# A change to a kernel

A Trainium2 kernel in raw Bass. Each change is traced through the code before it is run; then its result is given, and at the end why.

## The inputs

From the reference program:

~~~python
D_MODEL = 1024
BATCH = 1
SEQ = 512
DEPTH = 2
CHUNK = 64
N_MIXERS = 4
HEAD_DIM = 64
ROT_DIM = HEAD_DIM // 4
ROPE_THETA = 500000.0
NORM_EPS = 1e-6
QBLK = 128
NEG_INF = -1e30
A_HEADS = D_MODEL // HEAD_DIM
A_KV_HEADS = 4
WINDOW = 128
WIN_CHUNKS = WINDOW // CHUNK
B_HEADS = D_MODEL // (2 * HEAD_DIM)
C_HEADS = D_MODEL // HEAD_DIM
C_LOOKBACK = 8
MAX_REL = 256
D_HEADS = D_MODEL // HEAD_DIM
D_KV_HEADS = 4
IDX_HEADS = 8
IDX_DIM = 64
TOPK_MAX = 256
D_FF = 2816
CONV_W = 3
A_IN = (A_HEADS + 2 * A_KV_HEADS) * HEAD_DIM
B_IN = 3 * B_HEADS * 2 * HEAD_DIM
C_IN = 3 * C_HEADS * HEAD_DIM
D_IN = (D_HEADS + 2 * D_KV_HEADS) * HEAD_DIM + IDX_HEADS * IDX_DIM + IDX_DIM + IDX_HEADS
kernel_name = 'hybrid_chunk_causal_interleaved_trunk'
_drawn_inputs = setup_inputs
def setup_inputs(seed: int = 0) -> dict:
    key = jax.random.key(seed)
    ks = iter(jax.random.split(key, 32))
    f32 = jnp.float32
    def w(shape, fan_in):
        return jax.random.normal(next(ks), shape, f32) * fan_in ** -0.5
    def gain(shape):
        return 1.0 + 0.02 * jax.random.normal(next(ks), shape, f32)
    def small(shape, sc):
        return sc * jax.random.normal(next(ks), shape, f32)
    na, nb, nc, nd = (_n_layers_of(i) for i in range(N_MIXERS))
    x = jax.random.normal(next(ks), (BATCH, SEQ, D_MODEL), f32)
    offset = jax.random.randint(next(ks), (BATCH, 1), 0, 4096, dtype=jnp.int32)
    positions = (offset + jnp.arange(SEQ, dtype=jnp.int32)[None, :]).astype(jnp.int32)
    return {
        'x': x,
        'positions': positions,
        'attn_norm': gain((DEPTH, D_MODEL)),
        'ffn_norm': gain((DEPTH, D_MODEL)),
        'ffn_w_up': w((DEPTH, D_MODEL, 2 * D_FF), D_MODEL),
        'ffn_conv_w': w((DEPTH, CONV_W, D_FF), CONV_W),
        'ffn_conv_b': small((DEPTH, D_FF), 0.02),
        'ffn_w_down': w((DEPTH, D_FF, D_MODEL), D_FF),
        'a_w_in': w((na, D_MODEL, A_IN), D_MODEL),
        'a_sinks': small((na, A_HEADS), 0.5),
        'a_w_out': w((na, A_HEADS * HEAD_DIM, D_MODEL), A_HEADS * HEAD_DIM),
        'b_w_in': w((nb, D_MODEL, B_IN), D_MODEL),
        'b_lam_q1': small((nb, HEAD_DIM), 0.1),
        'b_lam_k1': small((nb, HEAD_DIM), 0.1),
        'b_lam_q2': small((nb, HEAD_DIM), 0.1),
        'b_lam_k2': small((nb, HEAD_DIM), 0.1),
        'b_subln': gain((nb, 2 * HEAD_DIM)),
        'b_w_out': w((nb, B_HEADS * 2 * HEAD_DIM, D_MODEL), B_HEADS * 2 * HEAD_DIM),
        'c_w_in': w((nc, D_MODEL, C_IN), D_MODEL),
        'c_rel_bias': small((nc, C_HEADS, 2 * MAX_REL + 1), 0.1),
        'c_w_out': w((nc, C_HEADS * HEAD_DIM, D_MODEL), C_HEADS * HEAD_DIM),
        'd_w_in': w((nd, D_MODEL, D_IN), D_MODEL),
        'd_idx_knorm': gain((nd, IDX_DIM)),
        'd_w_out': w((nd, D_HEADS * HEAD_DIM, D_MODEL), D_HEADS * HEAD_DIM),
        'final_norm': gain((D_MODEL,)),
    }
def setup_inputs(seed=0):
    import zlib
    import numpy as np
    out = dict(_drawn_inputs(seed))
    spreads = {}
    factors = {'attn_norm': 2.726,
     'ffn_conv_b': 3.625,
     'a_sinks': 64.0,
     'b_lam_q2': 190.151,
     'b_subln': 49.122,
     'final_norm': 23.215}
    for name, (base, spread) in spreads.items():
        noise = np.random.default_rng([zlib.crc32(name.encode()), seed]).standard_normal(out[name].shape)
        drawn = base * np.exp(spread * noise) if base else spread * noise
        out[name] = __import__('jax').numpy.asarray(drawn.astype(out[name].dtype))
    for name, factor in factors.items():
        out[name] = (out[name] * factor).astype(out[name].dtype)
    return out
~~~

## The kernel

This version passes the check below. Parts that the changes do not touch are left out, as marked.

~~~python
from contextlib import ExitStack
from itertools import chain
import math
import concourse.bass as bass
from concourse import mybir
P = 128
T = 512
NT = T // P
D = 1024
KC = D // P
HD = 64
UW = 384
# ... lines 13 to 16 left out
NEG = -1e30
SCALE = HD ** -0.5
THETA, ROT = 500000.0, HD // 4
HALF = ROT // 2
LAMBDA_INIT = 0.8 - 0.6 * math.exp(-0.3 * 1)
TWO_PI_PARTS = (6.28125, 0.0019350051879882812, 3.019916050561733e-07)
# ... lines 23 to 35 stand in the diff
    _landed += 16 * _dmas * (_n // 2)
    _parts += _cut * _n
ORDER = list(PHASES)
PER_UNIT_B = 3 + 4 * 4
R_CONVW, R_CONVB, R_ATTN, R_FFN, R_SUBLN, R_ALL = 0, 66, 88, 96, 104, 105
CONSTS = 1 + HALF + 4 + 10
# ... lines 42 to 49 left out
class Chain:
    def __init__(self, eng, sem):
        self.eng, self.sem, self.base, self.k = eng, sem, 0, 0
    def link(self, ins):
        ins.then_inc(self.sem, 1)
        self.k += 1
        self.eng.wait_ge(self.sem, self.base + self.k)
# ... lines 57 to 65 left out
def trunk(nc, x, positions, attn_norm, ffn_norm, ffn_w_up, ffn_conv_w, ffn_conv_b, ffn_w_down,
# ... lines 67 to 69 left out
    with ctx:
# ... lines 71 to 75 left out
        ones_d = sb("ones_d", [P, P])
# ... lines 77 to 83 left out
        w_hi = sb("w_hi", [P, 2, KC * UW], F32R)
        w_lo = sb("w_lo", [P, 2, KC * UW], F32R)
        xT = sb("xT", [P, KC, T])
        raw = sb("raw", [P, 2, KC * UW])
        htmp = sb("htmp", [P, 2, T])
        sq = sb("sq", [P, 2, T])
        rstd = sb("rstd", [P, T])
        vecs = sb("vecs", [P, 240])
        vecT = vecs[:, 0:2 * R_ALL].rearrange("p (l r) -> p l r", l=2)
        rstd_tok, lam_s = vecs[:, 2 * R_ALL:2 * R_ALL + 4], vecs[:, 2 * R_ALL + 4:2 * R_ALL + 8]
        eps, neglam, gainB = (vecs[:, 2 * R_ALL + i:2 * R_ALL + i + 1] for i in (8, 9, 10))
        nsink = sb("nsink", [P, UA * 4])
# ... lines 96 to 104 left out
        with ExitStack() as st:
            ot_hi = sb("ot_hi", [P, KC, T], F32R, st)
            ot_lo = sb("ot_lo", [P, KC, T], F32R, st)
            qk = sb("qk", [P, NT, UW], F32, st)
# ... lines 109 to 124 left out
        with ExitStack() as st:
            x_tok = sb("x_tok", [P, NT, D], F32, st)
# ... lines 127 to 133 left out
            ang = sb("ang", [P, NT, HALF], F32, st)
            turns = sb("turns", [P, NT, HALF], F32, st)
            angneg = sb("angneg", [P, NT, HALF], F32, st)
            lam = sb("lam", [P, 4, HD], F32, st)
            sink_in = sb("sink_in", [P, UA * 4], F32, st)
# ... lines 139 to 146 stand in the diff
        vec_landed = sem("vec_landed")
        sink_landed = sem("sink_landed")
        lam_landed = sem("lam_landed")
        pos_landed = sem("pos_landed")
        raw_landed = [sem("raw_landed0"), sem("raw_landed1")]
        hi_done = sem("hi_done")
        lo_done = sem("lo_done")
# ... lines 154 to 166 left out
        x_ready = sem("x_ready")
# ... lines 168 to 177 left out
        vlo_done = sem("vlo_done")
# ... lines 179 to 185 left out
        plo_done = sem("plo_done")
        s_done = sem("s_done")
        nb_done = sem("nb_done")
        exp_done = sem("exp_done")
# ... lines 190 to 195 left out
        oln_done = sem("oln_done")
        orstd_done = sem("orstd_done")
        otmp_done = sem("otmp_done")
        oproj_done = sem("oproj_done")
# ... lines 200 to 217 left out
        def qk_bank(u, c):
            return (TB, 2, 3)[c] if isinstance(u, int) and u == 0 else TB
        def pj(u, t):
            return t if isinstance(u, int) and u == 0 else PJ[t % 2]
        def values(kind, dst, s, t, bank):
            src = ps[:, bank, 2 * P:UW]
# ... lines 224 to 232 left out
        def outputs_a(dst, u, t, e):
            rows = slice(e * HD, (e + 1) * HD)
            src = ps[:, OBK, :].rearrange("p (j e c q) -> p e c j q", j=2, e=2, c=2)
# ... lines 236 to 243 left out
        def shifted(kept, tensor, u, half):
            rows = slice(half * HD, (half + 1) * HD)
# ... lines 246 to 248 left out
            return tensor[:, 0:2, :].rearrange("p c t -> p (c t)").rearrange("p (g c q) -> p g c q", g=2 * NT, c=2)
        block = ctx.enter_context(nc.Block())
        def first(ph):
            return PHASES[ph][0]
        def n_blocks(ph):
# ... lines 254 to 261 stand in the diff
            n = parts(ph)
            return i * n + (PHASES[ph][6] + (n if c is None else c + 1))
        def turn_of(ph, i, c):
            return (c + 2) % 4 if ph == "attnB" and isinstance(i, int) and i == 0 else c
        UNIT0 = {"A": 0, "B": UA}
        QFILLS = {"A": 3, "B": 2}
        FILL0 = {"A": 0, "B": UA * 3}
        NORM = {"A": 0, "F0": 1, "B": 2, "F1": 3}
        PHASE = {"A": "attnA", "B": "attnB"}
        def fill_no(kind, u, c):
            return u * QFILLS[kind] + (FILL0[kind] + c + 1)
        def tile_no(kind, u, t):
            return u * NT + (NT * UNIT0[kind] + t + 1)
        def layer(ph):
            return 0 if first(ph) < first("attnB") else 1
        def wait_used(eng, ph, i):
            l = layer(ph)
# ... lines 279 to 285 stand in the diff
                eng.wait_ge(down_done, KC * (l + 1))
            else:
                eng.wait_ge(down_used, i + ((FB - 1) * l + 1))
        @block.sync
        def _(sp):
            xv = x.rearrange("b (t p) d -> p (b t) d", p=P)
            sp.dma_start(pos_i[:, :], positions.rearrange("b (t p) -> (b t) p", p=P))\
              .then_inc(pos_landed, 16)
            sp.dma_start(grow[:, :], attn_norm[0].rearrange("(k p) -> k p", p=P))\
              .then_inc(gain_landed, 16)
            for t in range(NT):
                sp.dma_start(x_tok[:, t, :], xv[:, t, :]).then_inc(x_landed[t], 16)
            def load_attn(ph, s, i, chunks, signal):
                w, qw, kvw = (a_w_in, 256, 64) if ph == "attnA" else (b_w_in, P, P)
                wv = w[0].rearrange("(k p) n -> p k n", p=P)
                rv = raw[:, s, :].rearrange("p (k n) -> p k n", k=KC)
                sp.dma_start(rv[:, chunks, 0:qw], wv[:, chunks, bass.ds(i * qw, qw)]).then_inc(signal, 16)
                for side in range(2):
                    at = qw + side * kvw
                    sp.dma_start(rv[:, chunks, at:at + kvw],
                                 wv[:, chunks, bass.ds(i * kvw + (D if side == 0 else v_at(ph)), kvw)])\
                      .then_inc(signal, 16)
            def load(ph, s, turn, wait):
                i = 2 * turn + s
                if wait == "own":
                    sp.wait_ge(lo_done, part_done(ph, i - 2))
                elif wait == "before":
                    q = ORDER[ORDER.index(ph) - 1]
                    sp.wait_ge(lo_done, part_done(q, n_blocks(q) - 2 + s))
                if ph[:4] == "attn":
                    load_attn(ph, s, i, slice(0, KC), raw_landed[s])
# ... lines 317 to 324 stand in the diff
                    rv = raw[:, s, 0:cols(ph)].rearrange("p (k g n) -> p k g n", k=KC, g=2)
                    for g in range(2):
                        sp.dma_start(rv[:, :, g, :], wv[:, :, bass.ds(i * P + g * F, P)])\
                          .then_inc(raw_landed[s], 16)
                else:
                    wv = ffn_w_down[int(ph[4])].rearrange("(f p) n -> p f n", p=P)
                    sp.dma_start(raw[:, s, 0:D], wv[:, bass.ds(i, 1), :])\
                      .then_inc(raw_landed[s], 16)
            def v_at(ph):
                return D + 256 if ph == "attnA" else 2 * D
            def vectors(l):
                n = CONVW * FB
                sp.dma_start(vrow[R_CONVW:R_CONVW + n, l, :],
                             ffn_conv_w[l].rearrange("c (f p) -> (c f) p", p=P)).then_inc(vec_landed, 16)
                sp.dma_start(vrow[R_CONVB:R_CONVB + FB, l, :],
                             ffn_conv_b[l].rearrange("(f p) -> f p", p=P)).then_inc(vec_landed, 16)
                sp.dma_start(vrow[R_ATTN:R_ATTN + KC, l, :],
                             attn_norm[l].rearrange("(f p) -> f p", p=P)).then_inc(vec_landed, 16)
                sp.dma_start(vrow[R_FFN:R_FFN + KC, l, :],
                             ffn_norm[l].rearrange("(f p) -> f p", p=P)).then_inc(vec_landed, 16)
            load_attn("attnA", 0, 0, slice(0, KC // 2), half_landed)
            load_attn("attnA", 0, 0, slice(KC // 2, KC), raw_landed[0])
            load("attnA", 1, 0, None)
            vectors(0)
            vectors(1)
            sp.dma_start(vrow[R_SUBLN:R_SUBLN + 1, 1, :], b_subln).then_inc(vec_landed, 16)
            sp.dma_start(sink_in[:, :], a_sinks.partition_broadcast(P)).then_inc(sink_landed, 16)
            for i, v in enumerate((b_lam_q1, b_lam_k1, b_lam_q2, b_lam_k2)):
                sp.dma_start(lam[:, i, :], v.partition_broadcast(P)).then_inc(lam_landed, 16)
            for ph in ORDER:
# ... lines 355 to 357 left out
                if ph == "up1":
                    sp.wait_ge(olo_done, NT * UA + UB)
                    sp.dma_start(gain_end.rearrange("p a b -> p (a b)"), final_norm.partition_broadcast(P))\
# ... lines 361 to 364 left out
                else:
                    with sp.Fori(1, n_blocks(ph) // 2) as r:
# ... lines 367 to 369 left out
            half = D // 2
            for b in range(2 * NT):
                sp.wait_ge(y_out, b + 1)
                at = slice(b % 2 * half, (b % 2 + 1) * half)
                sp.dma_start(ov[:, b // 2, at], x_tok[:, b // 2, at]).then_inc(stored, 16)
            sp.wait_ge(stored, 16 * 2 * NT)
        @block.gpsimd
        def _(pool):
# ... lines 378 to 383 left out
            pool.memset(ones_d[:, :], 1.0 / D).then_inc(const_done, 1)
            pool.memset(eps[:, :], EPS).then_inc(const_done, 1)
# ... lines 386 to 395 left out
            def low(ph, s, i):
                n = cols(ph) // parts(ph)
                for c in range(parts(ph)):
                    at = slice(c * n, (c + 1) * n)
                    pool.wait_ge(hi_done, part_done(ph, i, c))
                    pool.tensor_tensor(w_lo[:, s, at], raw[:, s, at], w_hi[:, s, at].bitcast(F32),
                                       ALU.subtract).then_inc(lo_done, 1)
# ... lines 403 to 405 left out
        def _(pe):
            def hi_lo(out_, a_hi, a_lo, b_hi, b_lo, start, stop):
                pe.matmul(out_, a_lo, b_hi, start=start, stop=False)
                pe.matmul(out_, a_hi, b_lo, start=False, stop=False)
                return pe.matmul(out_, a_hi, b_hi, start=False, stop=stop)
# ... lines 411 to 430 left out
            def mean_square(norm):
                pe.wait_ge(ss_done, KC * norm)
                pe.matmul(ps[:, TB, :], ones_d[:, :], ssacc[:, :], start=True, stop=True)\
                  .then_inc(ms_done, 1)
            def mean_square_tok(norm):
                pe.wait_ge(ss_done, KC * norm)
# ... lines 437 to 440 left out
            def projection(kind, u, s, tiles):
                ph = PHASE[kind]
                wh = w_hi[:, s, :].rearrange("p (k n) -> p k n", k=KC)
                wl = w_lo[:, s, :].rearrange("p (k n) -> p k n", k=KC)
# ... lines 445 to 451 left out
                for t, kc in order:
                    tok = slice(t * P, (t + 1) * P)
                    if kc == 0 and not first_unit:
                        unit1 = isinstance(u, int) and u == 1 and t < 2
                        pe.wait_ge(vlo_done, tile0 + (t - NT + 1 if unit1 else t - 1))
                    if t == 0 and kc % 2 == 0:
                        pe.wait_ge(lo_done, part_done(ph, u, turn_of(ph, u, kc // 2)))
                    if first_unit and t == 0:
                        pe.wait_ge(hlo_done, KC * NORM[kind] + kc + 1)
# ... lines 461 to 475 left out
            def fill_qk(kind, u, c):
                if c == 0:
                    pe.wait_ge(rope_done, u + (UNIT0[kind] + 1))
                    if kind == "B" and not (isinstance(u, int) and u < 2):
                        pe.wait_ge(oln_done, u - 1)
# ... lines 481 to 505 left out
            def scores_a(u, t):
                if t == 0:
                    pe.wait_ge(tlo_done, fill_no("A", u, 2))
                if NT * u + t >= 2:
                    pe.wait_ge(plo_done, tile_no("A", u, t - 2))
                for j in range(2):
                    g = 2 * t + j
                    for m, (a, b) in enumerate(((qt_lo, qt_hi), (qt_hi, qt_lo), (qt_hi, qt_hi))):
                        for e in range(2):
                            rows = slice(e * HD, (e + 1) * HD)
# ... lines 516 to 518 left out
                    if t == 0 and j == 0:
                        for e in range(2):
                            rows = slice(e * HD, (e + 1) * HD)
# ... lines 522 to 524 left out
            def probs_a(u, t):
                pe.wait_ge(p_done, tile_no("A", u, t))
                transposes(s_bank(t), (0, 2, 1, 3), [prob[:, t % 2, k * P:(k + 1) * P] for k in range(4)])\
                    .then_inc(ptr_done, 1)
            def values_a(u, t):
                pe.wait_ge(plo_done, tile_no("A", u, t))
                if NT * u + t:
                    pe.wait_ge(olo_done, NT * u + t)
                if t == 0:
                    pe.wait_ge(vlo_done, NT * (u + 1))
# ... lines 535 to 537 left out
                for j in range(2):
                    q = slice(j * 2 * P, (j + 1) * 2 * P)
# ... lines 540 to 543 left out
                    ins = hi_lo(ps[:, OBK, q], vh, vl, pt_hi[:, 0, q], pt_lo[:, 0, q], start=True, stop=True)
                ins.then_inc(pv_done, 1)
            def unit_a(u):
                more = u + 1 < UA
                if u + 2 < UA:
                    ahead = projection("A", u + 2, u % 2, (0, 1))
# ... lines 550 to 560 stand in the diff
                scores_a(u, 2)
                run(slabs, n[1])
                probs_a(u, 1)
                run(slabs, n[2])
                values_a(u, 1)
                scores_a(u, 3)
# ... lines 567 to 587 left out
            def scores_b(u, t):
                if t == 0:
                    pe.wait_ge(tlo_done, fill_no("B", u, 1))
                pe.wait_ge(plo_done, tile_no("B", u, t - 2))
                q = slice(t * P, (t + 1) * P)
                n = (t + 1) * P
                for m, (a, b) in enumerate(((qt_lo, qt_hi), (qt_hi, qt_lo), (qt_hi, qt_hi))):
                    for e in range(2):
                        rows = slice(e * HD, (e + 1) * HD)
                        pe.matmul(ps[:, s_bank(t) + e, 0:n], a[rows, 0, q], b[rows, 1, 0:n], start=(m == 0),
                                  stop=False)
                for e in range(2):
                    rows = slice(e * HD, (e + 1) * HD)
# ... lines 601 to 603 left out
            def probs_b(u, t):
                pe.wait_ge(p_done, tile_no("B", u, t))
                transposes(s_bank(t), range(t + 1), [prob[:, t % 2, k * P:(k + 1) * P] for k in range(t + 1)])\
                    .then_inc(ptr_done, 1)
            def values_b(u, s, pair):
                t = 2 * pair + 1
                pe.wait_ge(plo_done, tile_no("B", u, t))
                if pair == 0:
                    pe.wait_ge(vlo_done, tile_no("B", u, NT - 1))
                    if not (isinstance(u, int) and u == 0):
                        pe.wait_ge(otmp_done, u)
                both = ps[:, OBK, (t - 1) * P:(t + 1) * P].rearrange("p (a q) -> p a q", a=2)
                passes = [(v, pt, k) for k in range(t) for v, pt in ((v_lo, pt_hi), (v_hi, pt_lo),
                                                                     (v_hi, pt_hi))]
                for i, (v, pt, k) in enumerate(passes):
                    ins = pe.matmul(both, v[:, s, k, :], pt[:, :, k * P:(k + 1) * P], start=(i == 0),
                                    stop=(i == len(passes) - 1))
                    if i == 0:
                        own = slice(t * P, (t + 1) * P)
                        for v, pt in ((v_lo, pt_hi), (v_hi, pt_lo), (v_hi, pt_hi)):
                            pe.matmul(ps[:, OBK, own], v[:, s, t, :], pt[:, 1, own], start=False, stop=False)
                ins.then_inc(pv_done, 2)
            def unit_b(u, s, more=True, more2=True):
# ... lines 627 to 639 stand in the diff
                run(slabs, n[1])
                probs_b(u, 1)
                run(slabs, n[2])
                values_b(u, s, 0)
                scores_b(u, 3)
# ... lines 645 to 652 left out
                    scores_b(u + 1, 0)
                probs_b(u, 3)
                run(slabs, n[7])
                values_b(u, s, 1)
                if more:
# ... lines 658 to 705 stand in the diff
            for u in range(UA):
                unit_a(u)
            def up_pair(l, r, is_first):
                ph, norm = f"up{l}", NORM["F0"] if l == 0 else NORM["F1"]
                for s in range(2):
                    pe.wait_ge(lo_done, part_done(ph, r * 2 + s))
                    if not is_first:
                        pe.wait_ge(u_done, r * 2 + (FB * l + s - 1))
# ... lines 714 to 720 stand in the diff
                    for g, kc in order:
                        if is_first and s == 0 and g == 0:
                            pe.wait_ge(hlo_done, KC * norm + kc + 1)
                        ins = hi_lo(ps[:, 2 * s + g, :], wh[:, kc, g, :], wl[:, kc, g, :],
                                    h_hi[:, kc, :], h_lo[:, kc, :], start=(kc == 0),
                                    stop=(kc == KC - 1))
                    ins.then_inc(up_done, 1)
                    if is_first and s == 0:
                        mean_square(norm)
            def down_pair(l, r, is_first, is_last):
# ... lines 731 to 738 left out
                for s, dc in order:
                    part = dc * parts(ph) // KC
                    if (s, part) not in begun:
                        pe.wait_ge(lo_done, part_done(ph, r * 2 + s, part))
# ... lines 743 to 747 left out
                    c = slice(dc * P, (dc + 1) * P)
                    ins = hi_lo(ps[:, dc, :], w_hi[:, s, c], w_lo[:, s, c],
# ... lines 750 to 753 left out
                    elif dc == (3 if is_first and s == 0 else KC - 1):
                        ins.then_inc(down_used, 1)
            def seed(t):
                for h in range(2):
                    for c in range(4):
                        pe.matmul(ps[:, 2 * t + h, c * P:(c + 1) * P], xT[:, 4 * h + c, t * P:(t + 1) * P],
                                  ident[:, :], is_transpose=True, start=(c == 0), stop=False)
            def down_tok_pair(r, is_first, is_last):
# ... lines 762 to 764 left out
                elif is_last:
# ... lines 766 to 772 left out
                for s, t in order:
                    if s not in begun:
                        pe.wait_ge(lo_done, part_done(ph, r * 2 + s))
# ... lines 776 to 780 left out
                    tok = slice(t * P, (t + 1) * P)
                    for h in range(2):
                        c = slice(h * T, (h + 1) * T)
                        ins = hi_lo(ps[:, 2 * t + h, :], u_hi[:, s, tok], u_lo[:, s, tok],
                                    w_hi[:, s, c], w_lo[:, s, c], start=False, stop=(is_last and s == 1))
# ... lines 786 to 808 left out
            with pe.Fori(1, UB // 2 - 1) as r:
                for s in range(2):
                    unit_b(r * 2 + s, s)
            unit_b(UB - 2, 0, more2=False)
            unit_b(UB - 1, 1, more=False, more2=False)
            out_projection(1)
            feed_forward(1)
        @block.scalar
        def _(act):
# ... lines 818 to 824 stand in the diff
                if c == 0 if wait is None else wait:
                    act.wait_ge(raw_landed[s], landed(ph, s, turn) if isinstance(turn, int)
                                else turn * (16 * PHASES[ph][3]) + landed(ph, s, 0))
                act.activation(w_hi[:, s, at], raw[:, s, at], ACT.Copy).then_inc(hi_done, 1)
            def high_after(ph, b, c=0):
                if b + 2 < n_blocks(ph):
                    high(ph, b % 2, b // 2 + 1, (ph, b), c)
                elif ph != ORDER[-1]:
                    high(ORDER[ORDER.index(ph) + 1], b % 2, 0, (ph, b), c)
            def high_whole(ph, b):
                for c in range(4):
                    high_after(ph, b, c)
            def gained(norm, dc, gain):
                act.wait_ge(x_ready, KC * norm + dc + 1)
                act.activation(h_hi[:, dc, :], xT[:, dc, :], ACT.Copy, scale=gain).then_inc(hhi_done, 1)
            def square(norm, dc):
                if KC * (norm - 1) + dc >= 2:
                    act.wait_ge(ss_done, KC * (norm - 1) + dc - 1)
                act.activation(sq[:, dc % 2, :], xT[:, dc, :], ACT.Square).then_inc(sq_done, 1)
            def rsqrt(norm, dst, src, scale=1.0):
                if norm != NORM["A"]:
                    act.wait_ge(ms_done, norm)
                act.activation(dst, src, ACT.Ln, bias=eps[:, :], scale=scale).then_inc(ln_done, 1)
                act.wait_ge(ln_done, norm + 1)
                act.activation(dst, dst, ACT.Exp, scale=-0.5).then_inc(rstd_done, 1)
            def take(kind, u, s, t):
                n = u * NT + (NT * UNIT0[kind] + t)
                if isinstance(u, int) and u == 0 and t == 0:
                    act.wait_ge(rstd_done, NORM[kind] + 1)
                act.wait_ge(proj_done, n + 1)
                b = pj(u, t)
                bank, scale = ps[:, b, :], rstd_tok[:, t:t + 1]
                if kind == "A":
                    act.activation(qk[:, t, 5 * HD:6 * HD], bank[:, 4 * HD:5 * HD], ACT.Copy, scale=scale)
                    act.activation(qk[:, t, 0:5 * HD], bank[:, 0:5 * HD], ACT.Copy, scale=scale)
                else:
                    act.activation(qk[:, t, 0:2 * P], bank[:, 0:2 * P], ACT.Copy, scale=scale)
                dst, src = values(kind, v_hi, s, t, b)
                act.activation(dst, src, ACT.Copy, scale=scale).then_inc(proj_out, 1)
            def high_qk(kind, u, c):
# ... lines 865 to 868 left out
                elif kind == "A":
# ... lines 870 to 878 left out
            def high_p(kind, u, t):
                act.wait_ge(ptr_done, tile_no(kind, u, t))
                act.activation(*probs(kind, pt_hi, t), ACT.Copy).then_inc(phi_done, 1)
            def exps_a(u, t):
                act.wait_ge(nb_done, NT * u + t + 1)
                act.activation(es[:, t, :], sd[:, t, :], ACT.Exp)
                for e in range(2):
                    for j in range(2):
                        k = 2 * e + j
                        ins = act.activation(prob[:, t % 2, k * P:(k + 1) * P],
                                             ps[:, s_bank(t) + e, j * P:(j + 1) * P], ACT.Exp,
                                             bias=nb[:, t, k:k + 1], scale=SCALE,
                                             accum_out=rowsum[:, t, k:k + 1])
                ins.then_inc(exp_done, 1)
            def exps_b(u, t):
# ... lines 894 to 899 left out
                ins.then_inc(exp_done, 1)
# ... lines 901 to 914 left out
            for kc in range(KC):
# ... lines 916 to 918 left out
                if kc < 4:
                    high("attnA", 0, 0, None, kc, wait=(kc == 2))
# ... lines 921 to 925 left out
            high("attnA", 1, 0, None, 0)
            for t in range(NT):
                take("A", 0, 0, t)
                if t < NT - 1:
                    high("attnA", 1, 0, None, t + 1)
# ... lines 931 to 944 left out
            def weights(u, c):
                if u < UA - 1:
                    high_after("attnA", u, c)
            first_scores("A", exps_a)
            for u in range(UA):
                more, more2 = u + 1 < UA, u + 2 < UA
# ... lines 951 to 975 left out
                if u == UA - 2:
                    high_whole("attnA", UA - 1)
                high_out_a(u, 2)
                high_p("A", u, 3)
                if more2:
                    take("A", u + 2, u % 2, 0)
                if more:
                    exps_a(u + 1, 0)
# ... lines 984 to 996 stand in the diff
                act.activation(u_hi[:, s, :], u_all[:, bass.ds(f, 1), :], ACT.Copy).then_inc(uhi_done, 1)
            def silu(l, s, f):
                act.wait_ge(conv_done, f + (FB * l + 1))
                act.activation(gated[:, s, :], conv[:, s, :], ACT.Silu).then_inc(silu_done, 1)
            def feed_forward(l):
# ... lines 1002 to 1007 left out
                for s in range(2):
                    high_whole(up, FB - 2 + s)
# ... lines 1010 to 1013 left out
                with act.Fori(0, FB // 2 - 1) as r:
                    for s in range(2):
                        wait_used(act, down, r * 2 + s)
                        high_u(l, s, r * 2 + (s + 2))
                        for c in range(parts(down)):
# ... lines 1019 to 1021 left out
                high("attnB", 0, 0, None, 2, wait=True)
                high("attnB", 0, 0, None, 3)
                for dc in range(KC):
                    gained(NORM["B"], dc, vecT[:, 1, R_ATTN + dc:R_ATTN + dc + 1])
                    if 3 <= dc < 5:
                        high("attnB", 0, 0, (down, FB - 2), dc - 3, wait=False)
                for dc in range(KC):
                    square(NORM["B"], dc)
                high_whole(down, FB - 1)
                act.preload_act_table_set("natural_log_exp_and_others")
                rsqrt(NORM["B"], rstd_tok[:, :], ps[:, OBK, 0:NT])
            after_out(0)
# ... lines 1034 to 1040 stand in the diff
            def high_out_b(u):
                act.wait_ge(otmp_done, u + 1)
                act.activation(ot_hi[:, bass.ds(u, 1), :], htmp[:, 0, :], ACT.Copy).then_inc(ohi_done, 1)
            def unit_b(u, s, more=True, more2=True):
                before = not (isinstance(u, int) and u == 0)
                def weights(c):
                    if isinstance(u, int) and u == UB - 1:
                        return
                    if isinstance(u, int):
                        high_after("attnB", u, c)
                    else:
                        high("attnB", s, r + 1, ("attnB", u), c)
# ... lines 1053 to 1079 left out
                if isinstance(u, int) and u == UB - 2:
                    high_whole("attnB", UB - 1)
                act.wait_ge(pv_done, tile_no("B", u, NT - 1))
                act.activation(sq[:, 0, :], ps[:, OBK, :], ACT.Square).then_inc(osq_done, 1)
                if more2:
# ... lines 1085 to 1090 left out
            with act.Fori(1, UB // 2 - 1) as r:
                for s in range(2):
                    unit_b(r * 2 + s, s)
            unit_b(UB - 2, 0, more2=False)
            unit_b(UB - 1, 1, more=False, more2=False)
            rsqrt_head(UB - 1)
            high_out_b(UB - 1)
            after_out(1)
            feed_forward(1)
            for t in range(NT):
# ... lines 1101 to 1106 left out
                act.activation(y_rstd[:, t:t + 1], y_ss[:, t, 1:2], ACT.Ln, bias=y_bias[:, t:t + 1],
                               scale=1.0 / D).then_inc(y_ln, 1)
                act.wait_ge(y_ln, t + 1)
                act.activation(y_rstd[:, t:t + 1], y_rstd[:, t:t + 1], ACT.Exp, scale=-0.5).then_inc(y_root, 1)
        @block.vector
        def _(dve):
            own = Chain(dve, dve_self)
# ... lines 1114 to 1120 stand in the diff
                                  ALU.subtract).then_inc(lo_done, 1)
            def low_after(ph, b, c=0):
                if b + 2 < n_blocks(ph):
                    low_w(ph, b % 2, b + 2, c)
                elif ph != ORDER[-1]:
                    low_w(ORDER[ORDER.index(ph) + 1], b % 2, b % 2, c)
            def low_whole(ph, b):
                for c in range(4):
                    low_after(ph, b, c)
            def add_squares(norm, dc):
                n = KC * (norm - 1) + dc
# ... lines 1132 to 1139 left out
            def low_h(norm, kc, gain):
                dve.wait_ge(hhi_done, KC * norm + kc + 1)
                dve.scalar_tensor_tensor(out=h_lo[:, kc, :], in0=xT[:, kc, :], scalar=gain,
                                         in1=h_hi[:, kc, :].bitcast(F32), op0=ALU.mult,
                                         op1=ALU.subtract).then_inc(hlo_done, 1)
            def rope(kind, u):
# ... lines 1146 to 1150 left out
                lo, hi = slice(0, HALF), slice(HALF, ROT)
# ... lines 1152 to 1158 left out
            def low_v(kind, u, s, t):
# ... lines 1160 to 1162 left out
                dve.scalar_tensor_tensor(out=dst, in0=src, scalar=rstd_tok[:, t:t + 1],
                                         in1=values(kind, v_hi, s, t, b)[0].bitcast(F32), op0=ALU.mult,
                                         op1=ALU.subtract).then_inc(vlo_done, 1)
            def low_qk(kind, u, c):
# ... lines 1167 to 1171 left out
                elif kind == "A":
# ... lines 1173 to 1175 left out
            def shift_v(u):
                dve.wait_ge(vlo_done, NT * (u + 1))
# ... lines 1178 to 1182 left out
            def low_p(kind, u, t):
                dve.wait_ge(phi_done, tile_no(kind, u, t))
                dst, src = probs(kind, pt_lo, t)
                dve.tensor_tensor(dst, src, probs(kind, pt_hi, t)[0].bitcast(F32), ALU.subtract)\
                   .then_inc(plo_done, 1)
# ... lines 1188 to 1196 left out
            def divide_a(u, t):
                dve.wait_ge(exp_done, NT * u + t + 1)
# ... lines 1199 to 1210 left out
            def combine_b(u, t):
                n = (t + 1) * P
                dve.wait_ge(exp_done, u * NT + (NT * UNIT0["B"] + t + 1))
# ... lines 1214 to 1239 left out
            dve.tensor_copy(vecT[:, 0, R_ATTN:R_ATTN + KC], ps[:, 6, 0:KC]).then_inc(posT_done, 1)
            dve.wait_ge(posT_done, 2)
            for kc in range(KC + 2):
                if kc < KC:
                    dve.wait_ge(x_tr, kc + 1)
                    dve.tensor_copy(xT[:, kc, :], ps[:, kc, :]).then_inc(x_ready, 1)
                if kc >= 2:
                    low_h(NORM["A"], kc - 2, vecT[:, 0, R_ATTN + kc - 2:R_ATTN + kc - 1])
            def little_vectors():
                dve.wait_ge(vecT_tr, 1)
                dve.tensor_copy(vecT[:, 0, 0:R_ATTN], ps[:, TB, 0:R_ATTN])
                dve.tensor_copy(vecT[:, 0, R_FFN:R_SUBLN], ps[:, TB, R_FFN:R_SUBLN]).then_inc(vecT_done, 1)
                dve.tensor_copy(vecT[:, 1, :], ps[:, TB, P:P + R_ALL]).then_inc(vecT_done, 1)
# ... lines 1253 to 1300 left out
            def weights_a(u, c):
                if u < UA - 1:
                    low_after("attnA", u, c)
            first_scores("A", maxima_a, divide_a)
            dve.wait_ge(lo_done, part_done("attnA", FIRST_LOWS - 1))
            for u in range(UA):
                more, more2 = u + 1 < UA, u + 2 < UA
# ... lines 1308 to 1335 left out
                if u == UA - 2:
                    low_whole("attnA", UA - 1)
# ... lines 1338 to 1341 left out
                if more2:
# ... lines 1343 to 1345 left out
                low_out_a(u, 3)
                if more:
                    maxima_a(u + 1, 1)
            def add_to_stream(norm, done, n, banks, gain, weights):
                late = KC + 1 if norm == NORM["B"] else 2 if gain else 1
# ... lines 1351 to 1357 stand in the diff
                    weights(dc)
                    if dc >= late:
# ... lines 1360 to 1368 stand in the diff
                dve.wait_ge(uhi_done, f + (FB * l + 1))
                dve.tensor_tensor(u_lo[:, s, :], u_all[:, bass.ds(f, 1), :].rearrange("p a b -> p (a b)"),
                                  u_hi[:, s, :].bitcast(F32), ALU.subtract).then_inc(ulo_done, 1)
            def gate(l, s, f):
                def w(row):
                    return vecT[:, l, bass.ds(f + row, 1)]
                a, c = normed[:, s, :], conv[:, s, :]
                dve.wait_ge(up_done, f + (FB * l + 1))
                own.link(dve.tensor_tensor(a, ps[:, 2 * s, :], rstd[:, :], ALU.mult))
# ... lines 1378 to 1383 left out
                own.link(dve.tensor_tensor(a, ps[:, 2 * s + 1, :], rstd[:, :], ALU.mult))
                dve.wait_ge(silu_done, f + (FB * l + 1))
                dve.tensor_tensor(u_all[:, bass.ds(f, 1), :].rearrange("p a b -> p (a b)"), gated[:, s, :],
                                  a, ALU.mult).then_inc(u_done, 1)
            def feed_forward(l):
                up, down = f"up{l}", f"down{l}"
                dve.wait_ge(rstd_done, (NORM["F0"] if l == 0 else NORM["F1"]) + 1)
# ... lines 1391 to 1396 left out
                for s in range(2):
                    gate(l, s, FB - 2 + s)
                    low_whole(up, FB - 2 + s)
                    low_u(l, s, s)
                with dve.Fori(0, FB // 2 - 1) as r:
                    for s in range(2):
                        low_u(l, s, r * 2 + (s + 2))
                        for c in range(parts(down)):
                            low_w(down, s, r * 2 + (s + 2), c)
                def weights(dc):
                    if 5 <= dc < 7:
                        low_w("attnB", 0, 0, dc - 5)
                if l == 0:
                    low_w("attnB", 0, 0, 2)
                    low_w("attnB", 0, 0, 3)
                    add_to_stream(NORM["B"], down_done, 0, range(KC), (1, R_ATTN), weights)
                    low_whole(down, FB - 1)
            after_out(0)
            feed_forward(0)
            def norm_head(u):
                dve.wait_ge(orstd_done, u + 1)
                dve.scalar_tensor_tensor(out=htmp[:, 0, :], in0=ps[:, OBK, :], scalar=gainB[:, :],
                                         in1=rstd[:, :], op0=ALU.mult, op1=ALU.mult).then_inc(otmp_done, 1)
            def low_out_b(u):
                dve.wait_ge(ohi_done, u + (NT * UA + 1))
                dve.tensor_tensor(ot_lo[:, bass.ds(u, 1), :].rearrange("p a b -> p (a b)"), htmp[:, 0, :],
                                  ot_hi[:, bass.ds(u, 1), :].rearrange("p a b -> p (a b)").bitcast(F32),
                                  ALU.subtract).then_inc(olo_done, 1)
            def unit_b(u, s, more=True, more2=True):
                before = not (isinstance(u, int) and u == 0)
# ... lines 1427 to 1520 left out
~~~

## The check

Each version is built for the chip and then run in the instruction-level simulator with its race detector on. The run must end, and the outputs must be finite and agree with the reference within bounds. A version can fail by a data race, a semaphore race, a deadlock, NaN or inf, wrong values, a read of memory that it has not written, or a refusal by the build. The simulator fills memory that was never written with NaN and refuses most reads of bytes that still belong to an earlier tile. The race detector takes semaphore waits and drains, with what follows from them, as order. Queue order serves between TensorE's matmuls and transposes, except in the row-tile case below; on another engine it does not order a compute instruction's write after an earlier compute instruction's read, whatever the distance. It also counts as data races, when nothing orders them, two engines on one PSUM bank and 32-partition quadrant, reads included; two matmuls from different row tiles of one tiling mode into one bank and quadrant; and two Pool instructions in which different Q7 cores both read or both write the same 16 partitions, the cores being counted from each operand's start partition. A wait on an engine's compute instruction covers its earlier compute instructions. Most reads of SBUF or PSUM bytes last written under another tensor's name are refused, padding included.

## Change 1, to the kernel above

~~~diff
--- before.py
+++ after.py
@@ -23,13 +23,14 @@
 ROUND = 12582912.0
 PI_BELOW = 3.1415925
 UA, UB = 4, 8
-OB, ODC = 4, 2
+OUT_BLOCKS = ((0, 3), (3, 3), (6, 1), (7, 1))
+OB = len(OUT_BLOCKS)
 PHASES = {}
 _first = _landed = _parts = 0
 for _name, _n, _cols, _dmas, _cut in (
-        ("attnA", UA, KC * UW, 3, 4), ("outA", OB, KC * ODC * P, 1, 4),
+        ("attnA", UA, KC * UW, 3, 4), ("outA", OB, None, 1, 4),
         ("up0", FB, KC * 2 * P, 2, 1), ("down0", FB, D, 1, 2),
-        ("attnB", UB, KC * UW, 3, 4), ("outB", OB, KC * ODC * P, 1, 4),
+        ("attnB", UB, KC * UW, 3, 4), ("outB", OB, None, 1, 4),
         ("up1", FB, KC * 2 * P, 2, 1), ("down1", FB, D, 1, 2)):
     PHASES[_name] = (_first, _n, _cols, _dmas, _landed, _cut, _parts)
     _first += _n
@@ -139,8 +140,9 @@
             angcos = sb("angcos", [P, NT, HALF], F32, st)
         ps = ctx.enter_context(nc.psum_tensor("ps", [P, 8, T], F32))
         PJ, TB, OBK = (0, 1), 6, 7
-        OUT_BANKS = ((0, 1, TB, 3), (0, 1, 2, 3))
+        OUT_BANKS = ((0, 1, TB, 3, 2, 5, 4, OBK), (0, 1, TB, 3, 2, 4, 5, OBK))
         OUT_AHEAD = (6, 7)
+        LAST_MS = 5
         def s_bank(t):
             return 2 + 2 * (t % 2)
         x_landed = [sem(f"x_landed{t}") for t in range(NT)]
@@ -254,8 +256,12 @@
             return PHASES[ph][1]
         def landed(ph, s, turn):
             return PHASES[ph][4] + 16 * PHASES[ph][3] * (turn + 1)
-        def cols(ph):
-            return PHASES[ph][2]
+        def cols(ph, i=0):
+            return KC * P * OUT_BLOCKS[i][1] if ph[:3] == "out" else PHASES[ph][2]
+        def out_block(dc):
+            for b, (dc0, n) in enumerate(OUT_BLOCKS):
+                if dc0 <= dc < dc0 + n:
+                    return b, dc - dc0
         def parts(ph):
             return PHASES[ph][5]
         def part_done(ph, i, c=None):
@@ -279,7 +285,7 @@
             if ph[:4] == "attn":
                 eng.wait_ge(proj_done, i * NT + (NT * (UNIT0[ph[4]] + 1)))
             elif ph[:3] == "out":
-                eng.wait_ge(oproj_done, i * ODC + (KC * l + ODC))
+                eng.wait_ge(oproj_done, KC * l + sum(OUT_BLOCKS[i]))
             elif ph[:2] == "up":
                 eng.wait_ge(up_done, i + (FB * l + 1))
             elif isinstance(i, int) and i == FB - 1:
@@ -317,8 +323,9 @@
                 elif ph[:3] == "out":
                     w = a_w_out if ph == "outA" else b_w_out
                     wv = w[0].rearrange("(k p) n -> p k n", p=P)
-                    rv = raw[:, s, 0:cols(ph)].rearrange("p (k n) -> p k n", k=KC)
-                    sp.dma_start(rv, wv[:, :, bass.ds(i * ODC * P, ODC * P)])\
+                    dc0, n = OUT_BLOCKS[i]
+                    rv = raw[:, s, 0:cols(ph, i)].rearrange("p (k n) -> p k n", k=KC)
+                    sp.dma_start(rv, wv[:, :, bass.ds(dc0 * P, n * P)])\
                       .then_inc(raw_landed[s], 16)
                 elif ph[:2] == "up":
                     wv = ffn_w_up[int(ph[2])].rearrange("(k p) n -> p k n", p=P)
@@ -550,11 +557,11 @@
                 elif more:
                     ahead = out_ahead(0, (0, 1), range(4))
                 else:
-                    ahead = chain(out_ahead(0, (2,), range(6)), out_ahead(0, (0, 1), range(4, 6)),
-                                  out_ahead(0, (3,), range(6)))
+                    ahead = chain(out_ahead(0, (2,), range(4)), out_ahead(0, (0, 1, 2), range(4, 6)),
+                                  *(out_ahead(0, (dc,), range(6)) for dc in (3, 4, 5)))
                 slabs = chain(projection("A", u + 1, (u + 1) % 2, (2, 3)) if more else (), ahead)
                 n = (4, 3, 5, 2, 2, 2, 1, 1, 4) if u + 2 < UA else (4, 3, 5, 1, 1, 1, 1, 1, 3) if more \
-                    else (3, 0, 3, 0, 3, 0, 1, 0, 4)
+                    else (4, 1, 4, 1, 4, 0, 2, 0, 4)
                 probs_a(u, 0)
                 run(slabs, n[0])
                 values_a(u, 0)
@@ -627,13 +634,14 @@
                 if more2:
                     ahead = projection("B", u + 2, s, (0, 1))
                 elif more:
-                    ahead = out_ahead(1, (0, 1), range(3))
+                    ahead = out_ahead(1, (0, 1), range(4))
                 else:
-                    ahead = chain(out_ahead(1, (0, 1), range(3, 7)), out_ahead(1, (3,), range(7)),
-                                  out_ahead(1, (2,), range(7)))
+                    ahead = chain(out_ahead(1, (0, 1), range(4, 6)), out_ahead(1, (2,), range(6)),
+                                  out_ahead(1, (0, 1, 2), range(6, 7)),
+                                  *(out_ahead(1, (dc,), range(7)) for dc in (3, 4, 5)))
                 slabs = chain(projection("B", u + 1, 1 - s, (2, 3)) if more else (), ahead)
-                n = (4, 4, 4, 2, 2, 1, 3, 3, 1) if more2 else (4, 4, 4, 1, 1, 1, 2, 1, 0) if more else \
-                    (4, 2, 2, 0, 4, 0, 0, 4, 1)
+                n = (4, 4, 4, 2, 2, 1, 3, 3, 1) if more2 else (4, 4, 4, 1, 2, 2, 2, 1, 0) if more else \
+                    (4, 2, 4, 0, 6, 0, 0, 5, 2)
                 probs_b(u, 0)
                 run(slabs, n[0])
                 scores_b(u, 2)
@@ -658,48 +666,59 @@
                     scores_b(u + 1, 1)
                 run(slabs, n[8])
                 pe.wait_ge(osq_done, u + 1)
-                pe.matmul(ps[:, TB, :], ones_d[:, :], osq[:, :], start=True, stop=True)\
+                pe.matmul(ps[:, TB if more else LAST_MS, :], ones_d[:, :], osq[:, :], start=True, stop=True)\
                   .then_inc(oms_done, 1)
                 run(slabs, 24)
             def out_products(l, dc, chunks):
-                ph, s = ("outA", "outB")[l], dc // ODC % 2
-                wh = w_hi[:, s, 0:cols(ph)].rearrange("p (k n) -> p k n", k=KC)
-                wl = w_lo[:, s, 0:cols(ph)].rearrange("p (k n) -> p k n", k=KC)
-                c = slice(dc % ODC * P, (dc % ODC + 1) * P)
+                ph, (b, e) = ("outA", "outB")[l], out_block(dc)
+                wh = w_hi[:, b % 2, 0:cols(ph, b)].rearrange("p (k n) -> p k n", k=KC)
+                wl = w_lo[:, b % 2, 0:cols(ph, b)].rearrange("p (k n) -> p k n", k=KC)
+                c = slice(e * P, (e + 1) * P)
                 for kc in chunks:
-                    ins = hi_lo(ps[:, OUT_BANKS[l][dc % 4], :], wh[:, kc, c], wl[:, kc, c],
+                    ins = hi_lo(ps[:, OUT_BANKS[l][dc], :], wh[:, kc, c], wl[:, kc, c],
                                 ot_hi[:, kc, :], ot_lo[:, kc, :], start=(kc == 0), stop=(kc == KC - 1))
                 if kc == KC - 1:
                     ins.then_inc(oproj_done, 1)
+            def bank_free(l, dc):
+                last = ("AB"[l], (UA, UB)[l] - 1)
+                if dc < 2:
+                    pe.wait_ge(vlo_done, tile_no(*last, NT - 1))
+                elif dc == 2 and l == 1:
+                    pe.wait_ge(oln_done, UB - 1)
+                elif dc == 3:
+                    pe.wait_ge(exp_done, tile_no(*last, 2))
+                elif dc == 4:
+                    pe.wait_ge(plo_done, tile_no(*last, 2))
+                elif dc == 5 and l == 0:
+                    pe.wait_ge(exp_done, tile_no(*last, 3))
+                elif dc == (6 if l == 0 else 5):
+                    pe.wait_ge(plo_done, tile_no(*last, 3))
+                elif dc == 6:
+                    pe.wait_ge(oln_done, UB)
+                elif dc == 7 and l == 1:
+                    pe.wait_ge(otmp_done, UB)
             def out_ahead(l, dcs, chunks):
                 ph = ("outA", "outB")[l]
                 for kc in chunks:
                     for dc in dcs:
-                        pe.wait_ge(lo_done, part_done(ph, dc // ODC, kc * parts(ph) // KC))
+                        pe.wait_ge(lo_done, part_done(ph, out_block(dc)[0], kc * parts(ph) // KC))
                         if kc == 0:
-                            last = ("AB"[l], (UA, UB)[l] - 1)
-                            if dc < 2:
-                                pe.wait_ge(vlo_done, tile_no(*last, NT - 1))
-                            elif dc == 2 and l == 1 or dc == 3 and l == 0:
-                                pe.wait_ge(plo_done, tile_no(*last, 2))
-                            elif dc == 3:
-                                pe.wait_ge(exp_done, tile_no(*last, 2))
+                            bank_free(l, dc)
                         pe.wait_ge(olo_done, NT * (kc // 2 + 1) if l == 0 else NT * UA + kc + 1)
                         out_products(l, dc, (kc,))
                         yield
             def out_projection(l):
                 pe.wait_ge(olo_done, NT * UA + UB * l)
-                norm = NORM["F0"] if l == 0 else NORM["F1"]
                 for dc in range(KC):
-                    if dc >= 4:
-                        pe.wait_ge(x_ready, KC * norm + dc - 3)
-                    ahead = OUT_AHEAD[l] if dc < 4 else 0
+                    ahead = OUT_AHEAD[l] if dc < 6 else 0
+                    if not ahead:
+                        bank_free(l, dc)
                     ph = ("outA", "outB")[l]
                     for c in range(parts(ph)):
                         n = KC // parts(ph)
                         rows = range(max(ahead, c * n), (c + 1) * n)
                         if rows:
-                            pe.wait_ge(lo_done, part_done(ph, dc // ODC, c))
+                            pe.wait_ge(lo_done, part_done(ph, out_block(dc)[0], c))
                             out_products(l, dc, rows)
             osq = sq[:, 0, :]
             start_unit0("A")
@@ -714,7 +733,7 @@
                     wh = w_hi[:, s, 0:cols(ph)].rearrange("p (k g n) -> p k g n", k=KC, g=2)
                     wl = w_lo[:, s, 0:cols(ph)].rearrange("p (k g n) -> p k g n", k=KC, g=2)
                     if is_first:
-                        pe.wait_ge(x_ready, KC * norm + (6 if s == 0 else KC))
+                        pe.wait_ge(x_ready, KC * norm + (2 if s == 0 else 5))
                     order = [(g, kc) for g in range(2) for kc in range(KC)]
                     if is_first and s == 0:
                         order.sort(key=lambda x: x[1])
@@ -818,7 +837,7 @@
             def high(ph, s, turn, used=None, c=0, wait=None):
                 if c >= parts(ph):
                     return
-                n = cols(ph) // parts(ph)
+                n = (cols(ph, 2 * turn + s) if ph[:3] == "out" else cols(ph)) // parts(ph)
                 at = slice(c * n, (c + 1) * n)
                 if used is not None and c == 0:
                     wait_used(act, *used)
@@ -984,13 +1003,12 @@
                 high_out_a(u, 3)
             def after_out(l):
                 ph, norm = ("outA", "outB")[l], NORM["F0"] if l == 0 else NORM["F1"]
-                for b in range(OB):
-                    for e in range(ODC):
-                        dc = ODC * b + e
-                        gained(norm, dc, vecT[:, l, R_FFN + dc:R_FFN + dc + 1])
-                        square(norm, dc)
-                        for c in range(2):
-                            high_after(ph, b, 2 * e + c)
+                for dc in range(KC):
+                    gained(norm, dc, vecT[:, l, R_FFN + dc:R_FFN + dc + 1])
+                    for b in {0: (0,), 3: (1,), 6: (2,)}.get(dc, ()):
+                        high_whole(ph, b)
+                    square(norm, dc)
+                high_whole(ph, 3)
                 rsqrt(norm, rstd[:, :], ps[:, TB, :])
             def high_u(l, s, f):
                 act.wait_ge(u_done, f + (FB * l + 1))
@@ -1034,7 +1052,8 @@
             feed_forward(0)
             def rsqrt_head(u):
                 act.wait_ge(oms_done, u + 1)
-                act.activation(rstd[:, :], ps[:, TB, :], ACT.Ln, bias=eps[:, :], scale=float(D // P))\
+                bank = LAST_MS if isinstance(u, int) and u == UB - 1 else TB
+                act.activation(rstd[:, :], ps[:, bank, :], ACT.Ln, bias=eps[:, :], scale=float(D // P))\
                    .then_inc(oln_done, 1)
                 act.wait_ge(oln_done, u + 1)
                 act.activation(rstd[:, :], rstd[:, :], ACT.Exp, scale=-0.5).then_inc(orstd_done, 1)
@@ -1114,7 +1133,7 @@
             def low_w(ph, s, i, c=0):
                 if c >= parts(ph):
                     return
-                n = cols(ph) // parts(ph)
+                n = (cols(ph, i) if ph[:3] == "out" else cols(ph)) // parts(ph)
                 at = slice(c * n, (c + 1) * n)
                 dve.wait_ge(hi_done, part_done(ph, i, turn_of(ph, i, c)))
                 dve.tensor_tensor(w_lo[:, s, at], raw[:, s, at], w_hi[:, s, at].bitcast(F32),
@@ -1351,7 +1370,7 @@
                 for dc in range(KC + late):
                     if dc < KC:
                         dve.wait_ge(done, n + dc + 1)
-                        dve.tensor_tensor(xT[:, dc, :], xT[:, dc, :], ps[:, banks[dc % len(banks)], :],
+                        dve.tensor_tensor(xT[:, dc, :], xT[:, dc, :], ps[:, banks[dc], :],
                                           ALU.add).then_inc(x_ready, 1)
                     if gain and 1 <= dc <= KC:
                         low_h(norm, dc - 1, vecT[:, gain[0], gain[1] + dc - 1:gain[1] + dc])
@@ -1360,9 +1379,8 @@
                         add_squares(norm, dc - late)
             def after_out(l):
                 def weights(dc):
-                    if 1 <= dc <= KC:
-                        for c in range(2):
-                            low_after(("outA", "outB")[l], (dc - 1) // ODC, 2 * ((dc - 1) % ODC) + c)
+                    for b in {2: (0,), 5: (1,), 6: (2,), 7: (3,)}.get(dc, ()):
+                        low_whole(("outA", "outB")[l], b)
                 add_to_stream(NORM["F0"] if l == 0 else NORM["F1"], oproj_done, KC * l, OUT_BANKS[l],
                               (l, R_FFN), weights)
             def low_u(l, s, f):
~~~

### Trace

1. The diff in order.
 - Constants: `OUT_BLOCKS` is (0,3),(3,3),(6,1),(7,1); OB stays 4; PHASES cols for out become None.
 - `OUT_BANKS` gets eight banks per layer; LAST_MS is bank 5.
 - `cols(ph, i)` and `out_block` are new.
 - wait_used: oproj_done threshold from `sum(OUT_BLOCKS[i])`.
 - SP load: out block of n*P columns.
 - unit_a and unit_b on PE: more early out slabs, new counts n.
 - PE: last head's mean square goes to bank 5; out_products, bank_free, out_ahead and out_projection are rewritten.
 - up_pair: x_ready thresholds 2 and 5.
 - ACT: high's size, after_out's placement of the weight copies, rsqrt_head's bank.
 - DVE: low_w's size, `banks[dc]`, after_out's weights at dc 2, 5, 6, 7.

2. Sizes. A three-wide block has 8*128*3 = 3072 columns, and the slot holds KC*UW = 3072, so it fits exactly. A quarter is 768 = two kc rows of 384. For one-wide blocks the quarter is 256 = two kc rows of 128. The index `kc * parts(ph) // KC` = kc//2 names the right quarter in both cases. None is never divided in the printed code, since `cols` branches on "out".

3. Counts. OB = 4, one DMA per block and 4 cuts, so `_landed` and `_parts` keep their values. wait_used gives 3, 6, 7, 8 for blocks 0 to 3, which are the products finished when each block is used up. `OUT_BLOCKS[i]` in load needs a Python int; whether SP's Fori is bypassed for a phase of two turns is in lines 361 to 364, left out.

4. Does up_pair overwrite a bank that is still to be added? s=0 writes banks 0 and 1, which are dc 0 and 1, and waits x_ready +2. s=1 writes banks 2 and 3, which are dc 4 and 3 in both layers, and waits +5. The adds are in order on DVE, so both are covered. The mean square writes TB (dc 2) after `pe.wait_ge(ss_done, KC * norm)`, later than that add.

5. Are the new product banks free? For layer 0, dc 3 (bank 3) waits exp of tile 2 and dc 4 (bank 2) waits plo of tile 2. dc 5 (bank 5) waits exp of tile 3; the transposes of tile 3 start at s_bank(3)=4. dc 6 (bank 4) waits plo of tile 3. dc 7 (bank 7) has no bank_free wait, but out_projection opens with `pe.wait_ge(olo_done, NT * UA + UB * l)`, 16, after the last head output was split. For layer 1, bank 5 holds the last mean square, and dc 6 waits oln_done UB, after ACT's Ln read it. dc 7 waits otmp_done UB, after norm_head read bank 7. dc 2 in layer 0 takes TB with no wait of its own; the last readers of TB are partly in lines left out.

6. Now the handshake of after_out(0), norm = 1. ACT per dc: gained(dc), which waits x_ready 8+dc+1; at dc 0, 3, 6 high_whole of block 0, 1, 2; then square(dc). After the loop comes `high_whole(ph, 3)`. DVE per dc: wait oproj_done dc+1, add, low_h(dc-1), weights(dc), then `if dc >= late:` add_squares(dc - late). late is 2, because gain is (l, R_FFN).

7. First trips. ACT dc 0: gained(0), then oproj_done ≥ 3, and block 2 is copied. PE reaches 3 without this ACT work, so it passes. DVE dc 2: low_h(1) needs gained(1), and weights(2) needs block 2's high parts, already issued before gained(1). Then add_squares(0) runs and ss_done = 1. ACT square(2) waits ss_done ≥ 1, and passes.

8. Middle trips. ACT dc 3: gained(3) after DVE's fourth add, then oproj_done ≥ 6. PE's dc 4 and 5 use block 1, already split, so block 3's high parts are copied. square(3) needs ss_done ≥ 2, given by DVE dc 3. DVE dc 5: low_h(4), low of block 3, add_squares(3), so ss_done = 4. ACT square(5) needs 4. DVE dc 6: add 6 needs oproj_done 7, whose block 2 was split at dc 2. weights(6) is low_whole(outA, 2), which is low_w of up0 block 0. It needs hi_done = 16+16+1 = 33, issued by ACT at dc 6 right after gained(6), before square(6). Then add_squares(4) runs and ss_done = 5.

9. Last trip. DVE dc 7: add 7 gives gained(7) its x_ready; low_h(6) is satisfied. weights(7) calls low_whole("outA", 3). As 3+2 is not below 4, that is low_w("up0", 1, 1, 0), waiting hi_done ≥ part_done(up0, 1, 0) = 1 + 32 + 1 = 34. add_squares(5) stands after it in the same trip. ACT passes square(6) with ss_done ≥ 5 and gained(7). square(7) then executes `act.wait_ge(ss_done, KC * (norm - 1) + dc - 1)`, which is 6.

10. Can anything else supply either side? ss_done stands at 5. The body of add_squares is left out, but mean_square's threshold of KC per norm and sq's two slots both fit one increment per dc: square 7 reuses the slot of square 5, so it waits for add_squares(5). The 34th hi_done increment is the high copy of up0 block 1, made only by `high_whole(ph, 3)` after square(7). Each engine's later instructions lie behind its wait, so DVE waits for 34, ACT for 6, and neither moves.

11. Was the same crossing open before? The old DVE weights(7) also asked for up0 block 1 (b = 3, c = 0). The old ACT issued that copy in trip dc 6, after square(6), which needs only 5. Moving it behind square(7) closes the cycle. PE cannot break it: it waits in up_pair for lo_done of up0, and no PE instruction increments hi_done or ss_done.

12. Weighing. The cycle needs no special timing, and it comes in layer 0's output projection on every schedule. The banks traced in step 5 have ordering waits; the unseen parts (TB's last readers, SP's loop) give no certain earlier fault. Forecast: ACT stops at square(7), DVE stops at the low copy of up0 block 1, and the run ends in a deadlock.

Verdict before the run: it deadlocks (chance of passing: 3 in 100).

### Result

The version deadlocked.

~~~text
DeadlockException: Deadlock detected!
simulate(): machine quiescent with 23 timeline(s) still parked — deadlock:
  Core 0: DVE waits for ACT, ACT waits for DVE.
  The program has branches, so an instruction said to be still to come may never run.
  Core 0: DVE is stuck at I-5730 (TensorTensor, kernel.py:1139): hi_done (Sem110) is 33 and must be >= 34. ACT I-4468 (Activation, kernel.py:8
~~~

## Trying a fix

Step 9 found this fault. DVE at I-5730 is `low_w("up0", 1, 1, 0)`: `hi_done` is 33 and must reach 34. The cut ACT entry fits `square(7)` waiting for `ss_done` 6. Issuing the block 1 copy before that square opens the cycle.

~~~diff
--- before.py
+++ after.py
@@ -1006,8 +1006,7 @@
                 for dc in range(KC):
                     gained(norm, dc, vecT[:, l, R_FFN + dc:R_FFN + dc + 1])
-                    for b in {0: (0,), 3: (1,), 6: (2,)}.get(dc, ()):
+                    for b in {0: (0,), 3: (1,), 6: (2,), 7: (3,)}.get(dc, ()):
                         high_whole(ph, b)
                     square(norm, dc)
-                high_whole(ph, 3)
                 rsqrt(norm, rstd[:, :], ps[:, TB, :])
             def high_u(l, s, f):
~~~

After `gained(7)` ACT needs only `oproj_done` 8 and the landed load, which follows the split of block 3 at DVE dc 5. `hi_done` reaches 34, DVE runs `add_squares(5)`, and `square(7)` passes. Layer 1 shares the code. Copy order and counts stay the same. The remaining risk is a hidden fault in the new bank waits, above all in layer 1, which the first run never reached. Chance of passing: 85 in 100.

The patched version passed the check.

The run confirms the cure in the check, in both layers; the patched version was not run on a chip. No overlap among the copies is undone and the change stays whole, but `square(7)` again stands behind the landing of the next phase's block 1 load, as it did before change 1. The cut ACT entry prints only an activation and the first digit of its line, which fits the activation in `high` as well as the one in `square`; that ACT stands at `square(7)` is read from the code, while the message itself gives DVE's wait and that each engine waits for the other. By the code, asking for that block's low copy in DVE trip 8 instead of trip 7 would also open the cycle; no run tested that.

## Why change 1 failed

The deciding rule comes from the code: an engine's wait must not stand before the increment that another engine needs in order to reach the one waited for. Before the change, the copy stood behind a square whose slot DVE had freed a trip earlier. A chip would hang too, since the cycle depends on no timing; not run.

The trace in hindsight. The forecast was right. Steps 9 and 10 decided it: each increment stood behind the other engine's wait.

Step 11 is false in "it waits in up_pair for lo_done of up0": DVE trip 6 has already made the low part of block 0, so `lo_done` meets that wait. By the printed lines `up_pair` would run on to `hlo_done` 16 at kc 7, with 15 there after `low_h(6)`. The cycle is unaffected.

Step 10 leaned on the left-out body of `add_squares` for one increment per trip. Steps 3 and 5 left open SP's loop and the last readers of TB. The patched version keeps both and passes, which settles them for the check only.

To carry over. When weight copies are regrouped between two engines that also pass a two-slot buffer back and forth, list both engines' waits and increments trip by trip and compare every trip, the last ones included. A copy that stands behind a slot wait must not be demanded by the other engine before it frees that slot.
